# A change to a kernel

A Trainium2 kernel in Tile. Each change is traced through the code before it is run; then its result is given, and at the end why.

## The inputs

From the reference program:

~~~python
D_MODEL = 2048
BATCH = 1
SEQ = 512
DEPTH = 1
CHUNK = 64
HEAD_DIM = 128
N_HEADS_SB = 8
N_HEADS_FOX = 8
W_SB = N_HEADS_SB * HEAD_DIM
W_FOX = N_HEADS_FOX * HEAD_DIM
MIX_WIDTH = W_SB + W_FOX
IN_COLS = 3 * W_SB + 3 * W_FOX + N_HEADS_FOX
D_FF = 4 * D_MODEL
Q_BLOCK = 128
EPS = 1e-6
kernel_name = "hybrid_stickbreaking_fox_block"
_drawn_inputs = setup_inputs
def setup_inputs(seed: int = 0) -> dict:
    key = jax.random.key(seed)
    ks = jax.random.split(key, 12)
    f32 = jnp.float32
    x = jax.random.normal(ks[0], (BATCH, SEQ, D_MODEL), f32)
    g_attn = 1.0 + 0.05 * jax.random.normal(ks[1], (DEPTH, D_MODEL), f32)
    w_in = jax.random.normal(ks[2], (DEPTH, D_MODEL, IN_COLS), f32) * D_MODEL ** -0.5
    b_f = jax.random.uniform(ks[3], (DEPTH, N_HEADS_FOX), f32, 1.0, 4.0)
    g_out_sb = 1.0 + 0.05 * jax.random.normal(ks[4], (DEPTH, W_SB), f32)
    g_out_fox = 1.0 + 0.05 * jax.random.normal(ks[5], (DEPTH, W_FOX), f32)
    w_out = jax.random.normal(ks[6], (DEPTH, MIX_WIDTH, D_MODEL), f32) * MIX_WIDTH ** -0.5
    g_mlp = 1.0 + 0.05 * jax.random.normal(ks[7], (DEPTH, D_MODEL), f32)
    w_up = jax.random.normal(ks[8], (DEPTH, D_MODEL, D_FF), f32) * D_MODEL ** -0.5
    w_down = jax.random.normal(ks[9], (DEPTH, D_FF, D_MODEL), f32) * D_FF ** -0.5
    g_final = 1.0 + 0.05 * jax.random.normal(ks[10], (D_MODEL,), f32)
    return {"x": x, "g_attn": g_attn, "w_in": w_in, "b_f": b_f,
            "g_out_sb": g_out_sb, "g_out_fox": g_out_fox, "w_out": w_out,
            "g_mlp": g_mlp, "w_up": w_up, "w_down": w_down, "g_final": g_final}
def setup_inputs(seed=0):
    import zlib
    import numpy as np
    out = dict(_drawn_inputs(seed))
    spreads = {}
    factors = {}
    for name, (base, spread) in spreads.items():
        noise = np.random.default_rng([zlib.crc32(name.encode()), seed]).standard_normal(out[name].shape)
        drawn = base * np.exp(spread * noise) if base else spread * noise
        out[name] = __import__('jax').numpy.asarray(drawn.astype(out[name].dtype))
    for name, factor in factors.items():
        out[name] = (out[name] * factor).astype(out[name].dtype)
    return out
~~~

## The kernel

This version passes the check below. Parts that the changes do not touch are left out, as marked.

~~~python
from contextlib import ExitStack
import concourse.bass as bass
import concourse.tile as tile
from concourse import mybir
from concourse._compat import with_exitstack
from concourse.masks import make_identity
F32 = mybir.dt.float32
F32R = mybir.dt.float32r
AF = mybir.ActivationFunctionType
ALU = mybir.AluOpType
PSUM = bass.MemoryType.PSUM
P = 128
NT = 512
TB = NT // P
D = 2048
KC = D // P
NH = 8
# ... lines 18 to 23 left out
NU = DFF // P // 2
# ... lines 25 to 28 left out
def block_kernel(ctx, tc, x, g_attn, w_in, b_f, g_out_sb, g_out_fox, w_out, g_mlp, w_up, w_down, g_final, y):
    nc = tc.nc
    pe, act, dve, pool, sp = nc.tensor, nc.scalar, nc.vector, nc.gpsimd, nc.sync
# ... lines 32 to 34 left out
    cp = ctx.enter_context(tc.tile_pool(name="const", bufs=1))
    wp = ctx.enter_context(tc.tile_pool(name="w", bufs=3))
# ... lines 37 to 40 left out
    dp = ctx.enter_context(tc.tile_pool(name="dp", bufs=1, space=bass.MemoryType.DRAM))
    lows, last_heads = [None], [None] * 5
    def split(hi, lo, src, scale=None):
        if scale is None:
            ins = act.copy(hi, src)
            lows[0] = dve.tensor_tensor(lo, src, hi.bitcast(F32), op=ALU.subtract)
        else:
            ins = act.mul(hi, src, scale)
# ... lines 49 to 77 left out
    ident = cp.tile([P, P], F32, name="ident")
# ... lines 79 to 84 left out
    g_up, g_sb, g_fx = g_rest[:, :KC], g_rest[:, KC:KC + NH], g_rest[:, KC + NH:]
# ... lines 86 to 89 left out
    sums = cp.tile([P, TB, 4], F32, name="ss1")
    ss1, last_sum, before_last = sums[:, :, :2], sums[:, 0, 2:3], sums[:, 1, 2:3]
    ss2 = cp.tile([P, TB, 4], F32, name="ss2")
# ... lines 93 to 98 left out
    A_ORDER = (1, 4, 5, 6, 2, 7, 3)
    ROOMS = [f"f{c}{p}" for c in "hl" for p in A_ORDER]
    EARLY = [ROOMS[i] for i in (0, 1, 2, 3, 12, 13, 6, 7)]
    form1 = ctx.enter_context(tc.tile_pool(name="form1", bufs=1, reuse_waits="tile"))
# ... lines 103 to 110 left out
    class Plan:
        def __init__(self):
            self.jobs = []
        def at(self, t, f, *args):
            self.jobs.append((t, len(self.jobs), f, args))
        def run(self):
            for _, _, f, args in sorted(self.jobs, key=lambda j: j[:2]):
                f(*args)
    class Piece:
        def __init__(self, src, a, b):
            self.src, self.a, self.b = src, a, b
# ... lines 122 to 124 left out
        def source(self):
            return self.raw
        def cast(self):
            self.hi, self.lo = (w.rearrange("p (a b) -> p a b", a=self.a) for w in hi_lo(self.a * self.b))
            act.copy(self.hi, self.source())
        def low(self):
            lows[0] = dve.tensor_tensor(self.lo, self.source(), self.hi.bitcast(F32), op=ALU.subtract)
# ... lines 132 to 147 left out
        def tile(*args, **kwargs):
            acc_turn[0] += 1
            return accs[1 - acc_turn[0] % 2].tile(*args, **kwargs)
# ... lines 151 to 163 left out
    with ExitStack() as stage:
        vf = stage.enter_context(tc.tile_pool(name="vf", bufs=1, reuse_waits="tile"))
        vq = [stage.enter_context(tc.tile_pool(name="vq0", bufs=1, side="right", reuse_waits="tile"))]
        vps = [stage.enter_context(tc.tile_pool(name=f"v{c}", bufs=1, space=PSUM, reuse_waits="tile")) for c in "xyz"]
# ... lines 168 to 181 left out
        plan = Plan()
# ... lines 183 to 207 left out
        def square_x(half, t, out=None):
            x_ = xt[half][:, :, t, :]
# ... lines 210 to 234 left out
        t0, step = 5.9, 1.93
        mm_at = {j: t0 + step * n for n, j in enumerate(seq)}
        pieces, room = {}, {}
        class Placed(Piece):
            def __init__(self, raw):
                self.raw, self.a, self.b = raw, *raw.shape[1:]
# ... lines 241 to 280 left out
        for k in range(2, K8):
# ... lines 282 to 286 left out
            cast, low = (-2.4, -1.4) if k == 2 else (-5.36, -3.91)
# ... lines 288 to 349 left out
        class Product(Piece):
            def __init__(self, p, group, a, T, first):
                self.p, self.a0, self.T, self.group = p, a, T, group
                self.a, self.b, self.first = 2, NV, first
                self.names = {1: ("11",), 2: ("21",), 3: ("22",), 5: ("11", "12", "11"), 6: ("11", "22", "11"),
                              4: ("21", "21", "11"), 7: ("12", "22", "12")}[p]
            def source(self):
                if self.p == 1 and self.group == 1:
                    return early_11[self.a0 // 4][:, self.a0 % 4:self.a0 % 4 + 2]
                return quads[self.group][self.names[0]][:, self.a0:self.a0 + 2]
            def sum(self):
                out, u, v = (quads[self.group][n][:, self.a0:self.a0 + 4] for n in self.names)
                dve.tensor_tensor(out, u, v, op=ALU.subtract)
# ... lines 363 to 368 left out
            def multiply(self):
                ps = self.T[0]
                for t in range(2):
                    ts = slice(t * P, (t + 1) * P)
                    for i in range(2):
                        k = self.a0 + i
                        lh, ll = self.left(k)
                        mm3(ps[:, t, :NV], lh[:, ts], ll[:, ts], self.hi[:, i, :], self.lo[:, i, :],
                            self.first and k == 0, k == K8 - 1)
# ... lines 378 to 390 left out
        def product(p, group, T, new=None, leads=(6.4, 4.2, 2.6)):
            t = TV + STARTS[group][p]
            if new is not None:
                plan.at(t - 0.01, new_bank, T, new)
            for n, a in enumerate(range(0, K8, 2)):
                w = Product(p, group, a, T, new is not None)
                tm = t + TP / 4 * n
                if group == 1:
                    if len(w.names) > 1 and a % 4 == 0:
                        plan.at(TV + SUMS[p][a // 4], w.sum)
                    plan.at(TV + CASTS[p][n], w.cast)
                    plan.at(TV + LOWS[p][n], w.low)
                else:
                    if len(w.names) > 1 and a % 4 == 0:
                        plan.at(tm - leads[0], w.sum)
                    plan.at(tm - leads[1], w.cast)
                    plan.at(tm - leads[2], w.low)
                plan.at(tm, w.multiply)
# ... lines 409 to 437 left out
        def added(name, T, t0, group, j):
            out = keep[name]
            for i in range(2):
                dve.scalar_tensor_tensor(out[:, i, :], T[0][:, i, :NV], r1s[0][:, t0 + i:t0 + i + 1], out[:, i, :], op0=ALU.mult, op1=ALU.add)
            sp.dma_start(vd[group][:, t0:t0 + 2, j * NV:(j + 1) * NV], out)
# ... lines 443 to 509 left out
        def open_quads():
            xr_cm.__exit__(None, None, None)
            vq.append(stage.enter_context(tc.tile_pool(name="vq1", bufs=1, side="right", reuse_waits="tile")))
# ... lines 513 to 517 left out
        for group in (1, 2):
# ... lines 519 to 521 left out
            T = {c: [None] for c in "xyz"}
# ... lines 523 to 542 left out
        for piece, load, cast, low in zip(first_pieces, (5.9, 6.0, END + 6 * TP), (21.1, 35.0, END + 7 * TP - 3.5), (22.55, 37.15, END + 7 * TP - 1.5)):
# ... lines 544 to 561 left out
    with tc.tile_pool(name="att", bufs=1, side="right", reuse_waits="tile") as at, \
            tc.tile_pool(name="attp", bufs=1, space=PSUM, reuse_waits="tile") as atp:
# ... lines 564 to 569 left out
        plan = Plan()
# ... lines 571 to 575 left out
            w = now["rw"] = at.tile([P, NT], F32, tag="uh4", name="rw")
# ... lines 577 to 621 left out
        class Head:
            def __init__(self, i):
                self.i, self.h = i, order[i]
# ... lines 625 to 684 left out
            def p_high(self):
                if self.i < 2 * NH - 1:
                    self.ph, self.pl = wide("ph", F32R), wide("pl", F32R)
                else:
                    both = at.tile([P, 2, 1280], F32R, tag="ws", name="p_last")
# ... lines 690 to 693 left out
            def product(self):
                v, hs = v_of[self.i // 2], slice(self.i % 2 * P, (self.i % 2 + 1) * P)
                if self.i == 2 * NH - 1:
                    oq = atp.tile([P, 1536], F32, tag="s", name="oq")
                    self.o, self.q = oq[:, :NT], oq[:, NT:2 * NT]
                else:
                    self.o, self.q = atp.tile([P, NT], F32, tag="o", name="o"), None
                for j in range(TB):
                    n = NT - j * P
                    js = slice(OFF_T[j], OFF_T[j] + n)
                    last_heads[0] = mm3(self.o[:, j * P:], v[0][:, j, hs], v[1][:, j, hs], self.ph[:, js], self.pl[:, js], j == 0, j == TB - 1)
# ... lines 705 to 737 left out
        class WeightSums:
            def __init__(self, m, ds, place):
                self.m, self.ds, self.place, self.n = m, ds, place, len(ds) * NT
            def load(self, sides=(0, 1)):
# ... lines 742 to 744 left out
                for s in sides:
                    src = w_out[(2 * self.m + s) * P:(2 * self.m + s + 1) * P].rearrange("p (j c) -> p j c", j=2)
                    sp.dma_start(self.b[:, 2 * s:2 * s + 2], src[:, :, self.ds[0] * NT:self.ds[0] * NT + self.n])
            def high(self, i):
                self.both = at.tile([P, 2, NT], F32R, tag="thi", name="tboth")
                act.copy(self.both[:, 0], self.q[(0, 2)[i]][:, :NT])
            def low(self, i):
                dve.tensor_tensor(self.both[:, 1], self.q[(0, 2)[i]][:, :NT], self.both[:, 0].bitcast(F32), op=ALU.subtract)
                sp.dma_start(wraws[i][:, self.m // 2, :, self.m % 2], self.both.bitcast(F32))
            def sum(self, i):
                out, u, v = ((0, 1, 0), (1, 3, 1), (3, 3, 0), (2, 2, 3))[i]
                dve.tensor_tensor(self.q[out], self.q[u], self.q[v], op=ALU.subtract)
# ... lines 757 to 759 left out
            def low_6(self):
                t2 = self.q[3][:, :NT]
# ... lines 762 to 810 left out
        TRI, TPER = 0.681, 27.05
        heads = [Head(i) for i in range(2 * NH)]
        T0 = 0.0
        begin_ = [T0 - 21.8] + [T0 + 0.0 + TPER * n for n in range(2 * NH)]
        for n in range(2 * NH + 1):
            t = TPER * n
            i_s, i_o = n - 1, n - 2
            if n < 2 * NH:
                pieces = []
                for a, (which, hf) in enumerate(((0, 0), (0, 1), (1, 0), (1, 1))):
# ... lines 821 to 823 left out
                    cast, low = ((-11.7, -6.9), (0.3, 5.4), (5.6, 10.9), (12.45, 13.95))[a]
                    load = cast - 16 if n != 2 or a else -21.4
                    if n == 1:
                        load = -23.0 if a == 0 else load
                        cast, low = ((-7.0, -5.0), (-3.0, -2.0), (2.9, 3.9), (8.5, 9.5))[a]
                    if n == 0:
                        cast, low, load = 16.3, 18.2, 0.3
# ... lines 831 to 840 left out
            else:
                pieces = []
                for a in range(4):
# ... lines 844 to 846 left out
                    cast, low = ((-11.7, -6.9), (0.3, 3.3), (9.0, 10.0), (13.0, 14.5))[a]
                    pieces.append(w.plan(plan, t + cast - 16, t + cast, t + low))
                unit = 0
# ... lines 850 to 870 left out
            if 0 <= i_o < 2 * NH - 2:
                H = heads[i_o]
                plan.at(t + 0.68, H.product)
# ... lines 874 to 878 left out
        for i, dt in ((2 * NH - 2, 1.0), (2 * NH - 1, 3.0)):
            H = heads[i]
            plan.at(t_end + dt, H.product)
# ... lines 882 to 886 left out
        for dt, f in ((16.25, widen_r1), (17.0, turn_r1), (17.5, lambda: act.copy(rb, now["rb"]))):
# ... lines 888 to 894 left out
        plan.run()
# ... lines 896 to 900 left out
    form2 = ctx.enter_context(tc.tile_pool(name="form2", bufs=1, reuse_waits="tile"))
    class form:
        @staticmethod
        def tile(*args, tag, **kwargs):
            return (form1 if tag in EARLY else form2).tile(*args, tag=tag, **kwargs)
    G_ORDER = (1, 2, 6, 5, 7, 3, 4)
    G = {p: [form.tile([P, NH, 2 * P], F32R, tag=ROOMS[2 * i + c], name=f"g{p}") for c in range(2)]
         for i, p in enumerate(G_ORDER)}
    F = {p: [None, None] for p in A_ORDER}
    def f_parts(p, a):
        t_ = F[p][a // 2 % 2]
        return [t_[:, a // 4 * 2 + a % 2, c, :] for c in range(2)]
    def f_both(p, a):
        return F[p][a // 2 % 2][:, a // 4 * 2 + a % 2].rearrange("p c n -> p (c n)")
    PAIRS = (0, 1, 4, 5, 6, 7, 2, 3)
    sm = ctx.enter_context(tc.tile_pool(name="sm", bufs=2, reuse_waits="tile"))
    xp_cm = tc.tile_pool(name="xp", bufs=1, reuse_waits="tile")
    xp = xp_cm.__enter__()
    ops, turns = ExitStack(), ExitStack()
    trp = turns.enter_context(tc.tile_pool(name="tr1", bufs=2, space=PSUM, side="right", reuse_waits="tile"))
    xd = [dp.tile([P, TB, NT], F32, name=f"xd{n}") for n in range(4)]
    def a_source(p, c, s=None):
        a11, a21, a12, a22 = (c[:, :, i, j:j + 2 * P] for i in range(2) for j in (0, 2 * P))
        s = a22 if s is None else s
        if p == 5:
            dve.tensor_tensor(s, a21, a22, op=ALU.add)
        if p == 6:
            dve.tensor_tensor(s, s, a11, op=ALU.subtract)
        if p == 7:
            dve.tensor_tensor(a21, a11, a21, op=ALU.subtract)
        if p == 3:
            dve.tensor_tensor(a12, a12, s, op=ALU.subtract)
# ... lines 933 to 938 stand in the diff
            cols = slice(2 * u * P, 2 * (u + 1) * P)
            rows_ = w_up.rearrange("(a i p) f -> i p a f", i=2, p=P)
            self.rows = rows_[0][:, :, cols], rows_[1][:, :, cols]
            self.b = []
            if u >= 2:
                self.load(0)
# ... lines 945 to 961 stand in the diff
                dve.tensor_tensor(b11, b12, b11, op=ALU.subtract)
# ... lines 963 to 972 stand in the diff
        def room(self, p):
            return [w.rearrange("p (a b) -> p a b", b=P) for w in hi_lo(2 * NT)]
        def parts(self, p):
            src = self.source(p)
            hi, lo = self.room(p)
            split(hi, lo, src)
            return hi, lo
        def multiply(self, p, parts):
            hi, lo = parts
            if self.A is None:
                self.A, self.C, self.B = (ups.tile([P, NT], F32, tag=c, name=f"ps{c}") for c in "acb")
                self.rest = self.B[:, 2 * P:]
                if not self.both:
                    self.A, self.B, self.C = (q[:, :2 * P] for q in (self.A, self.B, self.C))
            ps = {1: self.A, 6: self.A, 7: self.A, 4: self.A, 2: self.B, 5: self.C, 3: self.C}[p]
            if self.both:
                narrow_first = p in (2, 3, 4)
                for narrow in (narrow_first, not narrow_first):
                    for a in PAIRS:
                        last = a == PAIRS[-1] and narrow != narrow_first
                        if narrow:
                            ins = pe.matmul(ps[:, 2 * P:], lo[:, a, :], f_parts(p, a)[0], start=False, stop=last, skip_group_check=True)
                        else:
                            ins = pe.matmul(ps, hi[:, a, :], f_both(p, a), start=a == PAIRS[0] and p in (1, 5), stop=last, skip_group_check=True)
                return ins
            if p == 2:
                pe.matmul(self.rest, hi[:, 0, :], f_parts(p, PAIRS[0])[0], start=True, stop=True, skip_group_check=True)
# ... lines 1000 to 1009 stand in the diff
                    hidden[0] = sg[0].tile([P, 2, 2, NT], F32, tag="c", name="c", bufs=2)
                self.pair = hidden[0]
                self.c = hidden[0][:, self.u % 2]
                self.m6 = sm.tile([P, 2 * P], F32, tag="m6", name="m6l")
            if p == 2:
                self.l = sg[0].tile([P, 2, NT], F32, tag="l", name="l")
            t1, t2 = slice(0, 2 * P), slice(2 * P, NT)
            if p == 1:
                act.copy(self.B, self.A)
            at_ = {6: (1, t1), 2: (0, t1), 7: (1, t2), 4: (0, t2)}.get(p)
            if at_ is not None:
                ps = self.B if p == 2 else self.A
                act.copy(self.c[:, at_[0], at_[1]], ps[:, :2 * P])
                act.copy(self.m6 if p == 6 else self.l[:, at_[0], at_[1]], ps[:, 2 * P:])
        def sums(self, p):
            t1, t2 = slice(0, 2 * P), slice(2 * P, NT)
            if p == 7:
                for q, ps in ((self.c, self.C[:, :2 * P]), (self.l, self.C[:, 2 * P:])):
                    dve.tensor_tensor(q[:, 1, t2], q[:, 1, t2], ps, op=ALU.add)
            if p == 3:
                dve.tensor_tensor(self.c[:, 1, t1], self.c[:, 1, t1], self.C[:, :2 * P], op=ALU.add)
                dve.tensor_tensor(self.l[:, 1, t1], self.m6, self.C[:, 2 * P:], op=ALU.add)
                dve.tensor_tensor(self.c, self.c, self.l, op=ALU.add)
        def squares(self):
            act.activation(self.c, self.c, AF.Relu)
# ... lines 1035 to 1053 stand in the diff
                if p == 6:
# ... lines 1055 to 1066 stand in the diff
                act.activation(self.c, self.c, AF.Square)
    aps, bps, cps = (ops.enter_context(tc.tile_pool(name=f"{c}ps", bufs=1, space=PSUM, reuse_waits="tile")) for c in "abc")
    A, B, C = (q.tile([P, 2, NT], F32, name=f"acco{c}") for c, q in zip("abc", (aps, bps, cps)))
    A, B = (A, B), (B, A)
    S_OF = xp.tile([P, NH, 2 * P], F32, tag="hr1", name="s12")
    out_rows = w_out.rearrange("(m s p) c -> s p m c", s=2, p=P)
    def g_form(p, *parts):
        for m0, m1 in parts:
            a_form(p, mixed[:, 2 * m0:2 * m1].rearrange("p (m s) n -> p m s n", s=2), [g[:, m0:m1, :] for g in G[p]])
# ... lines 1076 to 1080 left out
    def out_piece(p, db, m0):
        hi, lo = (w.rearrange("p (a b) -> p a b", a=2) for w in hi_lo(2 * NT))
        if db == 0 and p in (1, 2):
            begun_ = [sp.dma_start(w.bitcast(F32), wraws[p - 1][:, m0 // 2, i]) for i, w in enumerate((hi, lo))][1]
        elif db == 0 and p == 6:
            begun_ = sp.dma_start(hi.bitcast(F32), whigh[:, m0 // 2])
            sp.dma_start(lo.bitcast(F32), wsums[:, m0 // 2, 3, db])
# ... lines 1088 to 1091 left out
        ps = {2: B[db], 5: C, 3: C}.get(p, A[db])
        for t in range(2):
            ts = slice(t * P, (t + 1) * P)
# ... lines 1095 to 1098 left out
    def out_weights(p, db, m0):
        raw = wp.tile([P, 2, NT], F32, tag="wraw", name="wo")
        cols = slice(db * NT, (db + 1) * NT)
        if p in (1, 2, 3):
            i, j = {1: (0, 0), 2: (1, 0), 3: (1, 1)}[p]
            begun_ = sp.dma_start(raw, out_rows[i][:, m0:m0 + 2, j * 2 * NT:(j + 1) * 2 * NT][:, :, cols])
        else:
            begun_ = sp.dma_start(raw, wsums[:, m0 // 2, {5: 0, 7: 1, 4: 2, 6: 3}[p], db])
        return raw, begun_
    units, casts = [], [None]
    first_loads = [(u, k, slice(a, a + 2)) for u in range(2) for k in range(2) for a in range(0, KC // 2, 2)]
    hr, quarter = [[None, None], [None, None]], {}
    def begin(t, j, db):
        if t + j + db == 0:
            quarter[t, j] = wp.tile([P, 2, NT], F32, tag="wraw", name="x2")
        else:
            quarter[t, j] = xp.tile([P, 2, NT], F32, tag="x2", name="x2", bufs=3)
        sp.dma_start(quarter[t, j], xq[:, 2 * t:2 * t + 2, (2 * j + db) * NT:(2 * j + db + 1) * NT])
    def take(p, db):
        q, ps = {1: ((0, 0), A[db]), 5: ((1, 1), C), 6: ((0, 1), A[db]), 2: ((0, 0), B[db]), 7: ((1, 1), A[db]),
# ... lines 1119 to 1144 stand in the diff
        a_form(p, hr[db][j], [F[p][db][:, 2 * j:2 * j + 2, c, :] for c in range(2)])
    pending = []
    for db in range(2):
        if db == 1:
            begin(0, 0, db)
        else:
            for p in (1, 2):
                g_form(p, (4, 8), (0, 2), (2, 3))
            with tc.issue_after(last_heads[2].ins):
# ... lines 1154 to 1157 left out
            with tc.issue_after(last_heads[3].ins):
                out_piece(1, 0, 6)
            with tc.issue_after(last_heads[2].ins):
                with tc.issue_after(last_heads[0].ins):
                    out_piece(1, 0, 0)
                    out_piece(2, 0, 4)
                with tc.issue_after(last_heads[1].ins):
# ... lines 1165 to 1170 left out
            last_heads[4] = lows[0]
        for i, p in enumerate(G_ORDER):
            for m0 in (2,) if db == 0 and p in (1, 2) else (4, 6, 0, 2):
                ins = out_piece(p, db, m0)
                if pending:
                    with tc.issue_after(casts[0].ins), tc.issue_after(lows[0].ins):
                        left_form(*pending.pop(0))
                if (db or p in (3, 4)) and m0 in (6, 2) and first_loads:
                    with tc.issue_after(ins.ins):
                        u, k, a = first_loads.pop(0)
                        units[u].load(k, a)
                if db == 0 and p in (6, 5, 7) and m0 == 2:
                    with tc.issue_after(ins.ins):
                        begin(*{6: (0, 1), 5: (1, 1), 7: (1, 0)}[p], db)
                if db == 0 and p in (6, 5) and m0 != 4:
                    with tc.issue_after(last_heads[4].ins):
                        g_form({6: 7, 5: 3}[p], {6: (4, 8), 0: (0, 2), 2: (2, 4)}[m0])
            if db == 0 and p == 5:
# ... lines 1189 to 1191 left out
                rw = ctx.enter_context(tc.tile_pool(name="rw", bufs=5, side="right", reuse_waits="tile"))
                units += [Unit(0), Unit(1)]
# ... lines 1194 to 1201 left out
            if len(squares) > 0:
                with ExitStack() as order_:
                    if casts[0] is not None:
                        order_.enter_context(tc.issue_after(casts[0].ins))
                    take_squares()
            if p in (2, 7, 3):
                turn_quarter(*{2: (0, 0), 7: (1, 1), 3: (0, 1)}[p], db)
            if db == 1 and p == 6:
                left_form(1, 1, 0)
            if db == 1 and p == 3:
                left_form(1, 1, 1)
                for j in range(2):
                    left_form(2, 1, j)
# ... lines 1215 to 1222 stand in the diff
    ups_cm = tc.tile_pool(name="ups", bufs=2, space=PSUM, reuse_waits="tile")
    ups = ups_cm.__enter__()
    GROUPS = [(0, 3), (3, 3)] + [(u, 4) for u in range(6, NU - 2, 4)]
    ufd, at_unit = {}, {}
    for u0, n in GROUPS:
        ufd[u0, n] = {p: dp.tile([P, 2, n, 2 * P], F32, name=f"ufd{p}_{u0}") for p in range(1, 8)}
        for j in range(n):
            at_unit[u0 + j] = (u0, n), j
    usd = [dp.tile([P, 2, 2, NT], F32, name=f"usd{u}") for u in range(2)]
    def form_steps(p, c, u):
        src = a_source(p, c)
        yield
        st = wp.tile([P, 2, 2, 2 * P], F32R, tag="wraw", name="st")
        act.copy(st[:, 0], src)
        yield
        dve.tensor_tensor(st[:, 1], src, st[:, 0].bitcast(F32), op=ALU.subtract)
        (g0, j0), (g1, j1) = (at_unit[u + i] for i in range(2))
        if g0 == g1:
            sp.dma_start(ufd[g0][p][:, :, j0:j0 + 2, :], st.bitcast(F32))
        else:
            for i, (g, j) in enumerate(((g0, j0), (g1, j1))):
                sp.dma_start(ufd[g][p][:, :, j, :], st[:, :, i, :].bitcast(F32))
    def last_steps(u, h):
        yield
        st = wp.tile([P, 2, NT], F32R, tag="wraw", name="su")
        act.copy(st[:, 0], hidden[0][:, u, h])
        yield
        dve.tensor_tensor(st[:, 1], hidden[0][:, u, h], st[:, 0].bitcast(F32), op=ALU.subtract)
        sp.dma_start(usd[u][:, :, h, :], st.bitcast(F32))
    ORDER = (1, 5, 2, 6, 3, 7, 4)
    UF_AT = dict(zip(ORDER, (1, 5, 6, 2, 7, 4, 3)))
# ... lines 1254 to 1258 left out
    def load_uf(p, group):
        uf[p] = form.tile([P, 2, group[1], 2 * P], F32R, tag=f"fh{UF_AT[p]}", name=f"uf{p}")
        sp.dma_start(uf[p].bitcast(F32), ufd[group][p])
    def load_b(group, db):
# ... lines 1263 to 1265 left out
        for s in range(2):
            for j in range(2):
                t_ = rw.tile([P, n, NT], F32, tag="rw", name="wd")
                c0 = j * 2 * NT + db * NT
                sp.dma_start(t_, rows_[s][:, :, c0:c0 + NT])
                b.append(t_)
        return b
    def multiply_down(ps, p, u0, hi, lo, first, last):
        m = hi.shape[1]
        for t in range(2):
            ts = slice(t * P, (t + 1) * P)
            for u in range(m):
                mm3(ps[:, t, :], uf[p][:, 0, u0 + u, ts], uf[p][:, 1, u0 + u, ts], hi[:, u, :], lo[:, u, :],
                    first and u == 0, last and u == m - 1)
    def down_source(p, b, u0, m):
        b11, b12, b21, b22 = (t_[:, u0:u0 + m] for t_ in b)
        if p == 5:
            dve.tensor_tensor(b11, b12, b11, op=ALU.subtract)
        if p == 6:
            dve.tensor_tensor(b11, b22, b11, op=ALU.subtract)
        if p == 4:
            dve.tensor_tensor(b21, b21, b11, op=ALU.subtract)
        if p == 7:
            dve.tensor_tensor(b12, b22, b12, op=ALU.subtract)
        return {1: b11, 2: b21, 5: b11, 6: b11, 4: b21, 7: b12, 3: b22}[p]
    def down_take(p, db, ps, first):
        if first:
            if p not in M:
                M[p] = form.tile([P, 2, 2, NT], F32, tag=f"fl{SUM_AT[p]}", name=f"m{p}")
            act.copy(M[p][:, :, db, :], ps)
        else:
            dve.tensor_tensor(M[p][:, :, db, :], M[p][:, :, db, :], ps, op=ALU.add)
    def down_room(m):
        return [w.rearrange("p (a b) -> p a b", a=m) for w in hi_lo(m * NT)]
    def second(p, b, db, n):
        src = down_source(p, b, 0, n)
        ps = M1[db] if p == 1 else dps.tile([P, 2, NT], F32, tag="dps", name="accd")
        for u0 in range(0, n, 2):
            m = min(2, n - u0)
            hi, lo = down_room(m)
            casts[0] = split(hi, lo, src[:, u0:u0 + m, :])
# ... lines 1307 to 1309 left out
    def add_residual(p, db):
        t0, j = {2: (0, 0), 3: (0, 1), 4: (1, 0), 7: (1, 1)}[p]
        r = wp.tile([P, 2, NT], F32, tag="wraw", name="xr")
        sp.dma_start(r, xd[2 * j + db][:, 2 * t0:2 * t0 + 2, :])
        yield
        for t in range(2):
            act.mul(r[:, t], r[:, t], v2[:, 2 * t0 + t:2 * t0 + t + 1])
        yield
        dve.tensor_tensor(M[p][:, :, db, :], M[p][:, :, db, :], r, op=ALU.add)
        if p == 7:
            dve.tensor_tensor(M[4][:, :, db, :], M[4][:, :, db, :], r, op=ALU.subtract)
# ... lines 1321 to 1349 stand in the diff
    ev = cp.tile([P, TB], F32, name="ev")
    dve.scalar_tensor_tensor(ev, v2, EPS, v2, op0=ALU.mult, op1=ALU.mult)
    xp_cm.__exit__(None, None, None)
    hx = ctx.enter_context(tc.tile_pool(name="hx", bufs=1, reuse_waits="tile"))
    more_parts.append(lambda: parts_at(hx, "hx"))
    sg_cm = tc.tile_pool(name="sg", bufs=1, reuse_waits="tile")
    sg.append(sg_cm.__enter__())
    turns.close()
    mps_cm = tc.tile_pool(name="mps", bufs=1, space=PSUM, side="right", reuse_waits="tile")
    mps = mps_cm.__enter__()
    M1 = [mps.tile([P, 2, NT], F32, tag="m1", name="m1_0")]
    todo += [(q, hidden[0], 0) for q in A_ORDER]
    class FirstDown:
        def source(self, i):
            return b_first[0][:, 2 * i:min(2 * i + 2, GROUPS[0][1])]
        def room(self, i):
            m = min(2, GROUPS[0][1] - 2 * i)
            return [w.rearrange("p (a b) -> p a b", a=m) for w in hi_lo(m * NT)]
        def multiply(self, i, parts):
            multiply_down(M1[0], 1, 2 * i, *parts, i == 0, i == 1)
        def copies(self, i):
            pass
        sums = copies
    made = {2: Unit(2), NU: FirstDown()}
    steps = [(u - i, p, n) for u in range(2, NU)
             for n, (i, p) in enumerate(((0, 1), (1, 4), (0, 5), (1, 3), (0, 6), (0, 2), (0, 7))) if u - i >= 2]
    steps += [(NU, 0, -1), (NU - 1, 4, -1), (NU, 1, -1), (NU - 1, 3, -1)]
    srcs, rooms = {}, {}
    def at_step(k):
        return (made[steps[k][0]], steps[k][1]) if 0 <= k < len(steps) else (None, None)
    def step_source(k):
        w, p = at_step(k)
        if w is not None and k not in srcs and k not in rooms:
            srcs[k] = w.source(p)
    def step_cast(k):
        w, p = at_step(k)
        if w is not None and k not in rooms:
            rooms[k] = w.room(p)
            act.copy(rooms[k][0], srcs[k])
    def step_low(k):
        w, p = at_step(k)
        if w is not None and k in srcs:
            hi, lo = rooms[k]
            lows[0] = dve.tensor_tensor(lo, srcs.pop(k), hi.bitcast(F32), op=ALU.subtract)
    going, later, pair_next = [], [], None
    def form_low():
        if going and going[0][1] == 2:
            next(going.pop()[0], None)
        if todo and not going:
            job = todo.pop(0)
            going.append([(form_steps if len(job) == 3 else last_steps)(*job), 1])
# ... lines 1401 to 1406 stand in the diff
        for k in range(len(steps)):
            n = steps[k][2]
            if n == 0 and steps[k][0] + 1 < NU:
                made[steps[k][0] + 1] = Unit(steps[k][0] + 1)
            if n == 0 and steps[k][0] + 1 == NU:
                for p in ORDER:
                    load_uf(p, GROUPS[0])
                b_first = load_b(GROUPS[0], 0)
            w, p = at_step(k - 1)
# ... lines 1416 to 1421 stand in the diff
            if later and next(later[0], 1):
                later.pop()
            step_low(k + 2)
            if n == 3:
                step_source(k + 5)
            step_source(k + 4)
            if w is not None:
                w.sums(p)
                if p == 3:
                    later.append(w.squares())
                    if w.u % 2 == 1 and w.u < NU - 2:
                        pair_next = w
# ... lines 1434 to 1440 stand in the diff
                w.multiply(p, rooms.pop(k))
    w, p = at_step(len(steps) - 1)
    w.finish(p)
    ups_cm.__exit__(None, None, None)
    mps2_cm = tc.tile_pool(name="mps2", bufs=1, space=PSUM, side="right", reuse_waits="tile")
    mps2 = mps2_cm.__enter__()
    M1.append(mps2.tile([P, 2, NT], F32, tag="m1", name="m1_1"))
    dps_cm = tc.tile_pool(name="dps", bufs=2, space=PSUM, reuse_waits="tile")
    dps = dps_cm.__enter__()
    more_parts.append(lambda: parts_at(form, "fl3"))
    turn[0] = 2 + len(more_parts)
    ws, us = {}, [None, None]
    def last_weights(n, at_):
        raw = rw.tile([P, 4, NT], F32, tag="rw", name="wl")
        f = 2 * (NU - 2)
        sp.dma_start(raw, w_down[f * P:(f + 4) * P, n * NT:(n + 1) * NT].rearrange("(a p) c -> p a c", p=P))
        for u in range(2):
            t_ = at_[u]([P, 2, 2, NT], f"ws{n}_{u}")
            ws[n, u] = (t_[:, 0], t_[:, 1])
            split(t_[:, 0], t_[:, 1], raw[:, 2 * u:2 * u + 2, :])
    def in_form(p):
        return lambda shape, name: form.tile(shape, F32R, tag=f"fh{UF_AT[p]}", name=name)
    def last_hidden(u, *tiles):
        us[u] = []
        for i in range(2):
            t_ = tiles[i]([P, 2, NT], f"us{u}_{i}")
            sp.dma_start(t_.bitcast(F32), usd[u][:, :, i, :])
# ... lines 1468 to 1475 left out
        g, db, i, p, u0 = down[k]
        return g, db, i, p, u0, min(2, GROUPS[g][1] - u0)
    with tc.manual_schedule(engines={pe.engine, act.engine, dve.engine}):
        for k in range(-4, len(down)):
# ... lines 1480 to 1484 left out
            if 0 <= k + 3 < len(down):
                rooms[k + 3] = down_room(down_at(k + 3)[5])
                act.copy(rooms[k + 3][0], srcs[k + 3])
# ... lines 1488 to 1492 left out
            if 0 <= k + 2 < len(down):
                dve.tensor_tensor(rooms[k + 2][1], srcs.pop(k + 2), rooms[k + 2][0].bitcast(F32), op=ALU.subtract)
            if 0 <= k + 4 < len(down):
                g1, db1, i1, p1, v0, m1 = down_at(k + 4)
                srcs[k + 4] = down_source(p1, bs[g1, db1], v0, m1)
# ... lines 1498 to 1507 left out
            if g == 2 and spare is None:
                sg_cm.__exit__(None, None, None)
                spare = ctx.enter_context(tc.tile_pool(name="spare", bufs=1, reuse_waits="tile"))
# ... lines 1511 to 1523 left out
    g, db, i, p = down[-1][:4]
# ... lines 1525 to 1533 left out
    both = form.tile([P, 2, 2, NT], F32R, tag=f"fh{UF_AT[1]}", name="us1")
# ... lines 1535 to 1538 left out
    def last_product(t, n, *banks):
        ts = slice(t * P, (t + 1) * P)
        parts = [slice(0, NT)] if (t, n) != (TB - 1, 3) else [slice(0, 2 * P), slice(2 * P, NT)]
        for ps, cols in zip(banks, parts):
            for i in range(4):
                wh, wl = ws[n, i // 2]
                mul = mm3(ps[:, cols], *(h[:, ts] for h in us[i // 2][i % 2]), wh[:, i % 2, cols], wl[:, i % 2, cols],
                          i == 0, i == 3)
        order_ = ExitStack()
        for j, (ps, cols) in enumerate(zip(banks, parts)):
            x2_ = x2(t, n)[:, cols]
            ins = dve.tensor_tensor(x2_, x2_, ps[:, cols], op=ALU.add)
# ... lines 1551 to 1613 left out
    for db in range(2):
# ... lines 1615 to 1617 left out
    four, mul = [], None
    for t in range(2, TB):
        for n in range(4):
# ... lines 1621 to 1623 left out
            with ExitStack() as order_:
                if mul is not None:
                    order_.enter_context(tc.issue_after(mul.ins))
                mul, ins = last_product(t, n, *banks)
# ... lines 1628 to 1655 left out
~~~

## The check

Each version is built for the chip and then run in the instruction-level simulator with its race detector on. The run must end, and the outputs must be finite and agree with the reference within bounds. A version can fail by a data race, a semaphore race, a deadlock, NaN or inf, wrong values, a read of memory that it has not written, or a refusal by the build. The simulator fills memory that was never written with NaN and refuses most reads of bytes that still belong to an earlier tile. Tile gives a tile its slot at its first write; tiles of one tag take their slots in the order in which the code first writes them, while other ready work may be reordered; a deadlock over slots is found when the kernel is built.

## Change 1, to the kernel above

~~~diff
--- before.py
+++ after.py
@@ -933,6 +933,7 @@
         return {1: a11, 2: a12, 5: s, 6: s, 4: a22, 7: a21, 3: a12}[p]
     def a_form(p, c, out, s=None):
         split(*out, a_source(p, c, s))
+    summed = {}
     class Unit:
         def __init__(self, u):
             self.u = u
@@ -945,17 +946,18 @@
                 self.load(1)
             self.A = None
             self.both = u >= 2
-            self.summed = False
+            self.summed = u < 2
         def load(self, i, a=slice(0, KC // 2)):
             if a.start == 0:
                 self.raw = rw.tile([P, KC // 2, 2 * P], F32, tag="rw", name="wu")
                 self.b.append([self.raw[:, :, j * P:(j + 1) * P] for j in range(2)])
             sp.dma_start(self.raw[:, a], self.rows[i][:, a])
-        def sums_ahead(self):
+        def sum_ahead(self, p):
             (b11, b12), (b21, b22) = self.b
-            dve.tensor_tensor(b11, b12, b11, op=ALU.subtract)
-            dve.tensor_tensor(b12, b22, b12, op=ALU.subtract)
-            self.summed = True
+            if p == 5:
+                dve.tensor_tensor(b11, b12, b11, op=ALU.subtract)
+            else:
+                dve.tensor_tensor(b12, b22, b12, op=ALU.subtract)
         def source(self, p):
             (b11, b12), (b21, b22) = self.b
             if p == 5 and not self.summed:
@@ -963,10 +965,7 @@
             if p == 6:
                 dve.tensor_tensor(b11, b22, b11, op=ALU.subtract)
             if p == 4:
-                with ExitStack() as order_:
-                    if self.summed:
-                        order_.enter_context(tc.issue_after(lows[0].ins))
-                    dve.tensor_tensor(b21, b21, b11, op=ALU.subtract)
+                dve.tensor_tensor(b21, b21, b11, op=ALU.subtract)
             if p == 7 and not self.summed:
                 dve.tensor_tensor(b12, b22, b12, op=ALU.subtract)
             return {1: b11, 2: b21, 5: b11, 6: b11, 4: b21, 7: b12, 3: b22}[p]
@@ -1000,10 +999,6 @@
             for a in PAIRS:
                 ins = mm3(ps, hi[:, a, :], lo[:, a, :], *f_parts(p, a), a == PAIRS[0] and p in (1, 5), a == PAIRS[-1])
             return ins
-        def product(self, p):
-            ins = self.multiply(p, self.parts(p))
-            self.finish(p)
-            return ins
         def copies(self, p):
             if p == 6:
                 if self.u % 2 == 0:
@@ -1035,19 +1030,12 @@
             yield
             act.activation(self.c, self.c, AF.Square)
         def finish(self, p):
-            if self.both:
-                self.copies(p)
-                self.sums(p)
-                if p == 3:
-                    for _ in self.squares():
-                        pass
-                return
-            if p == 2:
-                if self.u % 2 == 0:
-                    hidden[0] = rw.tile([P, 2, 2, NT], F32, tag="rw", name="c")
-                self.pair = hidden[0]
-                self.c = hidden[0][:, self.u % 2]
-            t1, t2 = slice(0, 2 * P), slice(2 * P, NT)
+            self.copies(p)
+            self.sums(p)
+            if p == 3:
+                for _ in self.squares():
+                    pass
+        def copied(self, p):
             if p in (1, 6, 7):
                 self.m = sm.tile([P, 2 * P], F32, tag="m6" if p == 6 else "m", name=f"s{p}", bufs=2 if p == 6 else 1)
                 act.copy(self.m, self.A)
@@ -1055,12 +1043,18 @@
                     self.m6 = self.m
                 if p == 1:
                     self.m1 = self.m
+            if p == 4:
+                act.copy(self.c[:, 0, 2 * P:], self.A)
+        def added(self, p):
+            t1, t2 = slice(0, 2 * P), slice(2 * P, NT)
+            if p == 2:
+                if self.u % 2 == 0:
+                    hidden[0] = rw.tile([P, 2, 2, NT], F32, tag="rw", name="c")
+                self.pair = hidden[0]
+                self.c = hidden[0][:, self.u % 2]
+                dve.tensor_tensor(self.c[:, 0, t1], self.m1, self.B, op=ALU.add)
             if p == 7:
                 dve.tensor_tensor(self.c[:, 1, t2], self.m, self.C, op=ALU.add)
-            if p == 2:
-                dve.tensor_tensor(self.c[:, 0, t1], self.m1, self.B, op=ALU.add)
-            if p == 4:
-                act.copy(self.c[:, 0, t2], self.A)
             if p == 3:
                 dve.tensor_tensor(self.c[:, 1, t1], self.m6, self.C, op=ALU.add)
                 act.activation(self.c, self.c, AF.Relu)
@@ -1119,26 +1113,33 @@
                  3: ((0, 1), C), 4: ((1, 0), A[db])}[p]
         for t in range(2) if p == 4 else [slice(0, 2)]:
             dve.tensor_tensor(quarter[q][:, t, :], quarter[q][:, t, :], ps[:, t, :], op=ALU.add)
+    def turn_group(t0, j, db, a):
+        x_ = quarter[t0, j]
+        tr = trp.tile([P, 2, 2 * P], F32, tag="tr", name="tr1")
+        for i in range(2):
+            for t in range(2):
+                pe.transpose(tr[:, i, t * P:(t + 1) * P], x_[:, t, (2 * a + i) * P:(2 * a + i + 1) * P], ident)
+        return tr
+    def take_group(t0, j, db, a, tr):
+        for i in range(2):
+            k = 4 * (2 * j + db) + 2 * a + i
+            act.mul(hr[db][j][:, a, i, t0 * 2 * P:(t0 + 1) * 2 * P], tr[:, i, :], g_up[:, k:k + 1])
     def turn_quarter(t0, j, db):
         n = 2 * j + db
         x_ = quarter[t0, j]
         if hr[db][j] is None:
             hr[db][j] = xp.tile([P, 2, 2, NT], F32, tag=f"hr{j}", name="hr")
         for a in range(2):
-            tr = trp.tile([P, 2, 2 * P], F32, tag="tr", name="tr1")
-            for i in range(2):
-                for t in range(2):
-                    pe.transpose(tr[:, i, t * P:(t + 1) * P], x_[:, t, (2 * a + i) * P:(2 * a + i + 1) * P], ident)
-            for i in range(2):
-                k = 4 * n + 2 * a + i
-                act.mul(hr[db][j][:, a, i, t0 * 2 * P:(t0 + 1) * 2 * P], tr[:, i, :], g_up[:, k:k + 1])
+            take_group(t0, j, db, a, turn_group(t0, j, db, a))
         sp.dma_start(xd[n][:, 2 * t0:2 * t0 + 2, :], x_)
         squares.append((t0, n, x_))
     squares = []
     def take_squares():
         t0, n, x_ = squares.pop(0)
         for t in range(2):
-            act.activation(x_[:, t, :], x_[:, t, :], AF.Square, accum_out=ss2[:, 2 * t0 + t, n:n + 1])
+            take_square(t0, n, x_, t)
+    def take_square(t0, n, x_, t):
+        act.activation(x_[:, t, :], x_[:, t, :], AF.Square, accum_out=ss2[:, 2 * t0 + t, n:n + 1])
     def left_form(p, db, j):
         if F[p][db] is None:
             F[p][db] = form.tile([P, 4, 2, 2 * P], F32R, tag=f"f{'hl'[db]}{p}", name=f"f{p}")
@@ -1215,8 +1216,12 @@
                 for q in (4, 5, 6):
                     left_form(q, 1, 1)
         if db == 1:
+            with tc.issue_after(lows[0].ins):
+                summed[7, 1, 1] = a_source(7, hr[1][1])
             with tc.issue_after(casts[0].ins):
                 begun = [units[0].parts(1), units[0].parts(2)]
+            for p in (5, 7):
+                units[0].sum_ahead(p)
         else:
             turn_quarter(1, 0, db)
     ops.close()
@@ -1321,29 +1326,69 @@
     hidden = {}
     todo, sg = [], []
     old = None
-    ins = units[0].multiply(1, begun[0])
-    with tc.issue_after(ins.ins):
-        turn_quarter(1, 0, 1)
-    units[0].multiply(2, begun[1])
-    units[0].finish(1)
-    units[0].finish(2)
-    for p in (1, 2):
-        ins = units[1].product(p)
-    for unit in units[:2]:
-        unit.sums_ahead()
-    left_form(4, 1, 0)
-    left_form(5, 1, 0)
-    for p in (5, 6, 7, 4, 3):
-        for j in range(2):
-            with tc.issue_after(ins.ins):
-                ins = units[j].product(p)
-            q = {5: 6, 6: 7, 7: 3}.get(p)
-            if q is not None:
-                with tc.issue_after(lows[0].ins):
-                    if (q, j) != (6, 0):
-                        left_form(q, 1, 1 - j)
-    while squares:
-        take_squares()
+    class Left:
+        def __init__(self, p, j):
+            self.p, self.c, self.at = p, hr[1][j], slice(2 * j, 2 * j + 2)
+        def sum(self):
+            self.src = a_source(self.p, self.c)
+        def cast(self):
+            if self.p == 4:
+                self.sum()
+            if F[self.p][1] is None:
+                F[self.p][1] = form.tile([P, 4, 2, 2 * P], F32R, tag=f"fl{self.p}", name=f"f{self.p}")
+            self.out = [F[self.p][1][:, self.at, c, :] for c in range(2)]
+            act.copy(self.out[0], self.src)
+        def low(self):
+            lows[0] = dve.tensor_tensor(self.out[1], self.src, self.out[0].bitcast(F32), op=ALU.subtract)
+    class FirstProduct:
+        def __init__(self, u, p):
+            self.unit, self.p, self.src = units[u], p, None
+        def sum(self):
+            self.src = self.unit.source(self.p)
+        def cast(self):
+            if self.src is None:
+                self.sum()
+            self.parts = self.unit.room(self.p)
+            act.copy(self.parts[0], self.src)
+        def low(self):
+            lows[0] = dve.tensor_tensor(self.parts[1], self.src, self.parts[0].bitcast(F32), op=ALU.subtract)
+        def multiply(self):
+            self.unit.multiply(self.p, self.parts)
+    plan, groups = Plan(), {}
+    last = (1, 0, 1)
+    plan.at(-2.9, units[0].multiply, 1, begun[0])
+    plan.at(0.0, units[0].multiply, 2, begun[1])
+    for a in range(2):
+        plan.at(2.95, lambda a=a: groups.update({a: turn_group(*last, a)}))
+        plan.at(4.05 + 0.95 * a, lambda a=a: take_group(*last, a, groups[a]))
+        plan.at((14.0, 19.7)[a], lambda a=a: take_square(1, 1, quarter[1, 0], a))
+    plan.at(2.96, lambda: sp.dma_start(xd[1][:, 2:4, :], quarter[1, 0]))
+    for u, p, begin_, total, cast, low in (
+            (1, 1, 3.8, None, -1.9, -0.8), (1, 2, 6.7, None, 0.5, 3.4), (0, 5, 9.55, None, 3.0, 4.65), (1, 5, 12.45, None, 7.2, 8.5),
+            (0, 6, 15.3, 10.4, 11.65, 12.85), (1, 6, 18.2, 11.6, 12.9, 14.8), (0, 7, 21.1, None, 15.6, 17.4), (1, 7, 24.0, None, 18.6, 19.3),
+            (0, 4, 26.9, 20.5, 21.8, 23.0), (1, 4, 29.8, 21.75, 24.4, 25.1), (0, 3, 32.7, None, 27.3, 29.2), (1, 3, 35.6, None, 30.2, 30.9)):
+        w = FirstProduct(u, p)
+        if total is not None:
+            plan.at(total, w.sum)
+        for t, f in ((cast, w.cast), (low, w.low), (begin_, w.multiply)):
+            plan.at(t, f)
+    for p, j, total, cast, low in ((7, 1, None, -1.0, 1.5), (4, 0, None, 5.95, 7.1), (5, 0, 7.8, 8.45, 9.7), (6, 0, 14.1, 14.85, 16.0),
+                                   (7, 0, 16.7, 17.45, 18.6), (3, 1, 24.2, 25.5, 26.35), (3, 0, 27.0, 28.4, 28.5)):
+        w = Left(p, j)
+        if total is not None:
+            plan.at(total, w.sum)
+        elif p == 7:
+            w.src = summed[7, 1, 1]
+        plan.at(cast, w.cast)
+        plan.at(low, w.low)
+    for t, f, u, p in ((0.1, "copied", 0, 1), (6.2, "added", 0, 2), (6.8, "copied", 1, 1), (12.5, "added", 1, 2), (18.25, "copied", 0, 6),
+                       (21.15, "copied", 1, 6), (24.05, "copied", 0, 7), (24.9, "added", 0, 7), (26.95, "copied", 1, 7),
+                       (27.7, "added", 1, 7), (29.85, "copied", 0, 4), (32.75, "copied", 1, 4)):
+        plan.at(t, getattr(units[u], f), p)
+    for t, p in ((2.2, 5), (5.9, 7)):
+        plan.at(t, units[1].sum_ahead, p)
+    with tc.manual_schedule(engines={pe.engine, act.engine, dve.engine}):
+        plan.run()
     v2 = cp.tile([P, TB], F32, name="v2")
     dve.tensor_reduce(v2, ss2, axis=mybir.AxisListType.X, op=ALU.add)
     dve.tensor_scalar(v2, v2, 1.0 / D, EPS, op0=ALU.mult, op1=ALU.add)
@@ -1401,6 +1446,8 @@
             next(going[0][0])
     with tc.manual_schedule(engines={pe.engine, act.engine, dve.engine}):
         for k in range(3):
+            if k == 2:
+                units[0].added(3)
             for step in (step_source, step_cast, step_low):
                 step(k)
         step_source(3)
@@ -1416,6 +1463,8 @@
             if w is not None:
                 w.copies(p)
             step_cast(k + 3)
+            if k == 0:
+                units[1].added(3)
             if going and going[0][1] == 1:
                 going[0][1] = 2
                 next(going[0][0])
@@ -1434,7 +1483,7 @@
             if not later and pair_next is not None:
                 todo += [(q, pair_next.pair, pair_next.u - 1) for q in A_ORDER]
                 pair_next = None
-            if n in (1, 3, 6, 5 if steps[k][0] % 2 else 2) or steps[k][0] < 4:
+            if n in (1, 3, 6, 5 if steps[k][0] % 2 else 2):
                 form_low()
             w, p = at_step(k)
             if w is not None:
~~~

### Trace

1. The diff in order.
 - `summed = {}` is added, and `self.summed = u < 2`. `sums_ahead` becomes `sum_ahead(p)`, in place on `rw` tiles.
 - `source(4)` loses its `issue_after`; `product` goes.
 - `finish` becomes copies/sums/squares. The first units get `copied` and `added` (tags `m`, `m6`, `c`).
 - `turn_quarter` is split into `turn_group` and `take_group`, and `take_squares` calls `take_square`.
 - At the end of db 1, `a_source(7, hr[1][1])` and the unit 0 sums run ahead.
 - The serial first-unit block becomes a `Plan` of `Left` and `FirstProduct` jobs under `manual_schedule`.
 - `added(3)` moves into the later loop; one `form_low` condition is dropped.

2. Are the ahead sums of unit 0 placed safely? `begun = [units[0].parts(1), units[0].parts(2)]` casts and lows b11 and b21 first. Then `sum_ahead(5)` writes b11 = b12 - b11, and `sum_ahead(7)` writes b12 = b22 - b12. p=5 needs the old b12 and goes first, so the values hold. `source(5)` and `source(7)` skip the sum because `summed` is true for u < 2.

3. Unit 1's sums: p=1 casts at -1.9 and lows at -0.8, both reading b11. `sum_ahead(5)` is at 2.2, and `sum_ahead(7)` is at 5.9. p=5 lows at 8.5, and p=6 overwrites b11 at 11.6. p=2 lows b21 at 3.4, and p=4 overwrites b21 at 21.75, after the p=6 low at 14.8. For unit 0: 5 low 4.65, 6 sum 10.4, 6 low 12.85, 4 sum 20.5. Every in-place write follows the reads of the value it destroys.

4. `a_source` in place for j=1: is a21 changed too early? `left_form(q, 1, 1)` for q in 4, 5, 6 stands in the loop above, so a21's use in p=5 is done before `summed[7, 1, 1]`. p=3 for j=1 at 24.2 reads a12 and s, which p=7 does not touch. This closes.

5. For j=0: `take_group` at 4.05 and 5.0 writes columns 256 to 511 of `hr[1][0]`, that is a21 and a22. `Left(4, 0)` casts a22 at 5.95 and lows at 7.1; p=5 rewrites a22 at 7.8 and lows at 9.7. p=6 rewrites it at 14.1 and lows at 16.0; p=7 rewrites a21 at 16.7 and lows at 18.6; p=3 follows at 27.0, 28.4 and 28.5. The sources are therefore right.

6. Small tiles and PSUM. Tag `m` has one slot: unit 0's m1 is written at 0.1 and last read at 6.2; unit 1's at 6.8 and 12.5; then unit 0's p=7 at 24.05 and 24.9, unit 1's at 26.95 and 27.7. Each read comes before the next write, so no slot cycle forms. Tag `m6` has two slots for the writes at 18.25 and 21.15. The A copy of p=1 at 0.1 precedes p=6 into A at 15.3 for unit 0; for unit 1 it is 6.8 against 18.2.

7. Now the other operand of each product: does every F part exist, in code order, before the multiply that reads it? `Plan.run` calls `f(*args)` sorted by time, so a job's whole set of instructions is traced at its time. The multiply of (u, p) is one job at `begin_`. The non-`both` path loops `for a in PAIRS: ins = mm3(ps, hi[:, a, :], lo[:, a, :], *f_parts(p, a), ...)`. `f_parts` gives `F[p][a // 2 % 2][:, a // 4 * 2 + a % 2, c, :]` for c = 0 and 1. For a=2 that is `F[p][1][:, 0, c, :]`, and for a=3 it is `F[p][1][:, 1, c, :]`. These are exactly the j=0 blocks, since `self.at = slice(0, 2)`.

8. By hand for p=5: multiply (0, 5) has `begin_` 9.55. `Left(5, 0)` has cast 8.45, low 9.7. So the high half is traced before the multiply and the low half after it. At trace time, `F[5][1][:, 0:2, 1, :]` has no writer. Could `left_form` have written it earlier? The loop's call is `left_form(q, 1, 1)`, which writes only blocks 2 and 3. The old explicit `left_form(5, 1, 0)` is removed. No printed line writes those bytes earlier.

9. Does the multiply really use the low half? `mm3` itself is left out, but it receives both halves, and the sibling `both` path multiplies hi by `f_both`, which spans both halves. So the low half is an operand of the hi product.

10. Could a wait rescue it? Dependencies are taken from access history in code order. The later low becomes a write after the read, and so waits for the multiply. PAIRS puts 2 and 3 last, yet those matmuls belong to the same job at 9.55, so all are traced before the low at 9.7. Under `manual_schedule` nothing printed moves the low ahead of a reader that precedes it.

11. What lies in those bytes? `F[5][1]` has tag `fl5`. ROOMS is fh1, fh4, fh5, fh6, fh2, fh7, fh3, fl1, fl4, fl5, so its index is 9, the slot of G_ORDER's entry 4, p=7, c=1. That G tile is [P, 8, 256], 2048 elements; the F tile is [P, 4, 2, 256], also 2048. The read bytes are G[7]'s, never rewritten by the new tile.

12. The rest: (0, 6) multiplies at 15.3 while `Left(6, 0)` lows at 16.0, so the same fault recurs. Product 7 (21.1 against 18.6), 4 (26.9 against 7.1) and 3 (32.7 against 28.5) are in order. (1, 5) at 12.45 is after 9.7.

13. The `hi_lo` ring and `wp` turns are left out, so slot pressure there cannot be counted. `added(3)` for both units runs before any printed step takes from `todo`: `form_low` first acts after `w.multiply` of k = 0 or later.

14. Weighing: the read at product (0, 5) precedes its writer on every schedule, and it is met before the p=6 one. The bytes belong to an earlier tile of the same slot, which the simulator refuses; wrong values would be the alternative if the check did not see it. The forecast is a refused read of another tile's data.

Verdict before the run: it reads memory that it has not written, or goes out of bounds (chance of passing: 6 in 100).

### Result

The version read memory that it had not written, or went out of bounds.

~~~text
RuntimeError: Attempt to read data for sbuf tensor f5_6851 (id: 867) accessed memory that's potentially conflicting with
  - g7_5614 (line 905, id: 696)
~~~

## Trying a fix

Steps 8 and 11 found this fault: `f5_6851` is `F[5][1]`, and `g7_5614` from line 905 is the earlier tile in its slot. Step 12's p=6 twin needs the same cure: each low must precede its unit 0 product, without moving product times.

~~~diff
--- before.py
+++ after.py
@@ -1373,5 +1373,5 @@
         for t, f in ((cast, w.cast), (low, w.low), (begin_, w.multiply)):
             plan.at(t, f)
-    for p, j, total, cast, low in ((7, 1, None, -1.0, 1.5), (4, 0, None, 5.95, 7.1), (5, 0, 7.8, 8.45, 9.7), (6, 0, 14.1, 14.85, 16.0),
+    for p, j, total, cast, low in ((7, 1, None, -1.0, 1.5), (4, 0, None, 5.95, 7.1), (5, 0, 7.8, 8.45, 9.5), (6, 0, 14.1, 14.85, 15.2),
                                    (7, 0, 16.7, 17.45, 18.6), (3, 1, 24.2, 25.5, 26.35), (3, 0, 27.0, 28.4, 28.5)):
         w = Left(p, j)
~~~

The lows at 9.5 and 15.2 follow their casts at 8.45 and 14.85 and precede the products at 9.55 and 15.3, so every `F` half has a writer first. No other vector job changes place, and no tile or byte is added. The left-out `hi_lo` ring remains a risk: three operand rooms are live at 3.0. That weighs lightly, as the other printed orders hold. Chance of passing: 85 in 100.

The patched version passed the check.

The run confirms that with the two lows at 9.5 and 15.2 the version passes. It does not show either move alone: both lows moved together, so the p=6 move is not proven separately, and the patched version was not run on a chip. The patch cures the fault: the writes now come first in the program. It gives up no part of the change, and product times stay. The forecast's risk from the left-out `hi_lo` ring did not appear.

## Why change 1 failed

`Plan.run` sorts the jobs by time, and that order is the program's order, from which dependencies are drawn. A product therefore waits only for halves whose write is traced before it; a low traced afterwards waits for the product instead.

Before the change, `left_form(5, 1, 0)` stood ahead of the product loop, and `left_form(6, 1, 0)` was called after unit 1's product 5, ahead of both products 6. Each call wrote the high and the low half together.

On a chip the product would take stale g7 bytes as the low part and give wrong sums. Not run.

The trace in hindsight. The forecast was right. Steps 8 and 11 decided it and hold. One detail of step 1 is false: `c` is not a tag there, since `added` takes that tile with `tag="rw", name="c"`. This does not touch the forecast. The result bears on step 9's doubt, since `mm3` is left out: the low half is read. It also bears out step 10: nothing reordered the low ahead. The message does not name the p=6 read of step 12; it was not reached, and the patched version removes it too.

To carry over. When serial calls become a timed plan, compare for each product its time with the last write time of every operand half, the low part included, because the sort fixes which comes first.
